# A change to a kernel

A Trainium2 kernel in raw Bass. Each change is traced through the code before it is run; then its result is given, and at the end why.

## The inputs

From the reference program:

~~~python
D_MODEL = 1024
BATCH = 1
SEQ = 256
DEPTH = 2
N_META = 16
D_CONV = 512
CONV_A_WIDTH = 3
DN_HEADS = 4
DN_HEAD_DIM = 128
DN_DIM = DN_HEADS * DN_HEAD_DIM
DN_CONV_WIDTH = 4
DN_CHUNK = 64
D_MIX = D_CONV + DN_DIM
IN_DIM = 3 * D_CONV + 4 * DN_DIM + 2 * DN_HEADS
SWA_HEADS = 16
SWA_KV_HEADS = 4
SWA_HEAD_DIM = 64
SWA_WINDOW = 128
SWA_BLOCK = 128
D_FF = 2816
FFN_CONV_WIDTH = 3
EPS = 1e-6
N_EVEN = (DEPTH + 1) // 2
N_ODD = DEPTH // 2
N_HEADS = 16
HEAD_DIM = D_MODEL // N_HEADS
D_FF_2 = 4 * D_MODEL
N_MIXERS = 2
N_A_LAYERS = (DEPTH + 1) // 2
N_B_LAYERS = DEPTH // 2
NUM_BUCKETS = 32
MAX_DISTANCE = 128
MOBA_BLOCK = 256
MOBA_TOPK = 3
MOBA_Q_CHUNK = 64
DSA_Q_LORA = 256
DSA_KV_LORA = 256
IDX_HEADS = 8
IDX_DIM = 64
DSA_TOPK_MAX = 256
DSA_Q_CHUNK = 128
DSA_IN_DIM = DSA_Q_LORA + DSA_KV_LORA + IDX_DIM + IDX_HEADS
NEG = -1e30
_drawn_inputs = setup_inputs
def setup_inputs(seed=0):
    out = dict(first_inputs(seed))
    for name, value in second_inputs(seed + 1).items():
        if name != "x":
            out[name + "_2"] = value
    return out
def setup_inputs(seed=0):
    import zlib
    import numpy as np
    out = dict(_drawn_inputs(seed))
    spreads = {}
    factors = {'swa_q_norm_w': 5.555,
     'swa_k_norm_w': 5.458,
     'swa_sinks': 8.0,
     'dsa_g_q_2': 3.002,
     'dsa_g_kv_2': 4.969}
    for name, (base, spread) in spreads.items():
        noise = np.random.default_rng([zlib.crc32(name.encode()), seed]).standard_normal(out[name].shape)
        drawn = base * np.exp(spread * noise) if base else spread * noise
        out[name] = __import__('jax').numpy.asarray(drawn.astype(out[name].dtype))
    for name, factor in factors.items():
        out[name] = (out[name] * factor).astype(out[name].dtype)
    return out
~~~

## The kernel

This version passes the check below. Parts that the changes do not touch are left out, as marked.

~~~python
from contextlib import ExitStack
import numpy as np
import concourse.bass as bass
from concourse import mybir
F32 = mybir.dt.float32
F32R = mybir.dt.float32r
ALU = mybir.AluOpType
ACT = mybir.ActivationFunctionType
AX_X = mybir.AxisListType.X
P = 128
D = 1024
KD = D // P
META = 16
SEQ = 256
T = META + SEQ
DFF = 2816
DFF2 = 4096
GATES = DFF // P
# ... lines 19 to 27 left out
LINEARS = (
    ("mix_in", 29, KD, 1, 1), ("mix_out", 8, KD, 1, 1),
    ("up0", 2 * GATES, KD, 1, 1), ("down0", 8, GATES, 2, 1),
    ("swa_in", 12, KD, 1, 1), ("swa_out", 8, KD, 1, 1),
    ("up1", 2 * GATES, KD, 1, 1), ("down1", 8, GATES, 2, 1),
    ("moba_in", 24, KD, 1, 1), ("moba_out", 8, KD, 1, 1),
    ("mlp_up0", DFF2 // P, KD, 1, 1), ("mlp_down0", 8, DFF2 // P, 4, 1),
    ("dsa_in", 6, KD, 1, 1), ("dsa_q", 12, 2, 1, 4), ("dsa_k", 8, 2, 1, 4), ("dsa_v", 2, KD, 1, 1),
    ("dsa_out", 8, KD, 1, 1),
    ("mlp_up1", DFF2 // P, KD, 1, 1), ("mlp_down1", 8, DFF2 // P, 4, 1),
# ... lines 38 to 59 left out
class Linear:
    def __init__(self, name, tiles, chunks, per_tile, per_piece, piece0, tile0):
        self.name, self.tiles, self.chunks = name, tiles, chunks
        self.per_tile, self.per_piece = per_tile, per_piece
        self.piece0, self.tile0 = piece0, tile0
        self.pieces = tiles * per_tile // per_piece
        self.width = chunks * per_piece // per_tile * P
def plan():
    out, piece, tile = {}, 0, 0
    for name, tiles, chunks, per_tile, per_piece in LINEARS:
        out[name] = Linear(name, tiles, chunks, per_tile, per_piece, piece, tile)
        piece += out[name].pieces
        tile += tiles
    return out, piece
LIN, NPIECES = plan()
WIDTHS = [lin.width for lin in LIN.values() for _ in range(lin.pieces)]
IN_UP = 3
def build(nc, x_t, weights, params_d, consts_d, rel_scratch, out_t):
    ctx = ExitStack()
    with ctx:
        sems = {}
        def S(name):
            if name not in sems:
                sems[name] = ctx.enter_context(nc.semaphore(name))
            return sems[name]
        base = (nc.sbuf_base + 31) // 32 * 32
        words = (nc.sbuf_usable_end - base) // 4 // 8 * 8
        ctx.enter_context(nc.sbuf_tensor("slab", [P, words], F32))
        top, where = [0], {}
        def place(at, name, shape, dt=F32):
            n = 1
            for s in shape[1:]:
                n *= s
            assert at + n <= words, (name, at + n, words)
            return nc.alloc_sbuf_tensor_at(name, shape, dt, offset=base + 4 * at), at + (n + 7) // 8 * 8
        def sb(name, shape, dt=F32):
            at = top[0]
            t, top[0] = place(at, name, shape, dt)
            where[t.name] = at
            return t
        raw = sb("raw", [P, RING, SLOT])
        w_hi = sb("w_hi", [P, RING, SLOT], F32R)
        w_lo = sb("w_lo", [P, RING, SLOT], F32R)
        h = sb("h", [P, KD, T])
        x_hi = sb("x_hi", [P, KD, T], F32R)
        x_lo = sb("x_lo", [P, KD, T], F32R)
        y_hi = sb("y_hi", [P, KD, T], F32R)
        y_lo = sb("y_lo", [P, KD, T], F32R)
        prm = sb("prm", [P, NPARAM])
        cst = sb("cst", [P, NCONST])
        rstd = sb("rstd", [P, T])
        std = sb("std", [P, T])
        sq = sb("sq", [P, T])
        acc = sb("acc", [P, T])
        eps = sb("eps", [P, 2])
        gb = sb("gb", [P, 2, IN_UP + T])
        cb = sb("cb", [P, 2, T])
        sg = sb("sg", [P, 2, T])
        vr = sb("vr", [P, 2, T])
        av = sb("av", [P, 2, T])
        small = sb("small", [P, 64])
        relv = sb("relv", [HEADS, VLEN])
        u_at = top[0]
        u_end = words
        a2, _ = place(u_at, "a2", [P, GATES, 2, T], F32R)
        m2, _ = place(u_at, "m2", [P, DFF2 // P, 2, SEQ], F32R)
        x2, _ = place(where[x_hi.name], "x2", [P, 2, KD, T], F32R)
        def U(specs, at):
            out = []
            for name, shape in specs:
                t, at = place(at, name, shape)
                out.append(t)
            assert at <= u_end, (specs[-1][0], at, u_end)
            return out
        def sb_alias(name, shape, over):
            return place(where[over.name], name, shape)[0]
        def C(name, n=P):
            a, w = CONST_AT[name]
            return cst[0:n, a:a + w]
        def prm_col(name, j=0, n=P):
            a = PARAM_AT[name][0] + j
            return prm[0:n, a:a + 1] if isinstance(a, int) else prm[0:n, bass.ds(a, 1)]
        bank = [ctx.enter_context(nc.psum_tensor(f"bank{i}", [P, 512], F32)) for i in range(8)]
        ident = C("ident")
        block = ctx.enter_context(nc.Block())
        landed = [S(f"landed{i}") for i in range(RING)]
        hi_ready = S("hi_ready")
        lo_ready = S("lo_ready")
        piece_used = S("piece_used")
        evac_done = S("evac_done")
        x_hi_ready, x_lo_ready = S("x_hi_ready"), S("x_lo_ready")
        y_hi_ready, y_lo_ready = S("y_hi_ready"), S("y_lo_ready")
        a_ready, a_hi_ready, a_lo_ready = S("a_ready"), S("a_hi_ready"), S("a_lo_ready")
        acc_done, ms_done, std_done, rstd_done = (S("acc_done"), S("ms_done"), S("std_done"),
                                                  S("rstd_done"))
        loaded = S("loaded")
        part_loaded = [S(f"part_loaded{i}") for i in range(KD // 2)]
        eps_set = S("eps_set")
        dve_own, act_own, pool_own = S("dve_own"), S("act_own"), S("pool_own")
        out_done = S("out_done")
        NORMS = {"mix_in": 0, "up0": 1, "swa_in": 2, "up1": 3, "moba_in": 4, "mlp_up0": 5,
                 "dsa_in": 6, "mlp_up1": 7, "final": 8}
        Y0 = {"mix_out": 0, "swa_out": 8, "moba_out": 16, "dsa_q": 24, "dsa_out": 28}
        A0 = {"down0": 0, "down1": GATES, "mlp_down0": 2 * GATES,
              "mlp_down1": 2 * GATES + DFF2 // P}
        PAIR0 = {"up0": 0, "up1": GATES}
        PART0 = {"dsa_q": 0, "dsa_k": 9}
        ACT0 = {"up0": 0, "up1": GATES, "mlp_up0": 2 * GATES, "mlp_up1": 2 * GATES + DFF2 // P}
        NORM_W = {"mix_in": ("attn_w", 0), "up0": ("ffn_w", 0), "swa_in": ("attn_w", 8),
                  "up1": ("ffn_w", 8), "moba_in": ("ln_attn", 0), "mlp_up0": ("ln_mlp", 0),
                  "dsa_in": ("ln_attn", 8), "mlp_up1": ("ln_mlp", 8)}
        RESID = {"mix_out": "up0", "down0": "swa_in", "swa_out": "up1", "down1": "moba_in",
                 "moba_out": "mlp_up0", "mlp_down0": "dsa_in", "dsa_out": "mlp_up1",
                 "mlp_down1": "final"}
        ORDER = [name for name, *_ in LINEARS]
# ... lines 175 to 181 stand in the diff
            if name == "swa_out" or (name == "up1" and t % 2 == 0):
                return META - LAG, SEQ + LAG
            return (META, SEQ) if name in SECOND or name in ("up1", "down1") else (0, T)
        def inputs(name, c, t=0):
            a, n = cols(name, t)
            if name in NORMS:
                return x_hi[:, c, a:a + n], x_lo[:, c, a:a + n]
            if name in ("down0", "down1"):
                return a2[:, c, 0, a:a + n], a2[:, c, 1, a:a + n]
            if name in ("mlp_down0", "mlp_down1"):
                return m2[:, c, 0, :], m2[:, c, 1, :]
            if name == "dsa_k":
                c += 2
            return y_hi[:, c, a:a + n], y_lo[:, c, a:a + n]
        def both_parts(name, c):
            if name in NORMS:
                return x2[:, :, c, META:T]
            return a2[:, c, :, META:T] if name == "down1" else m2[:, c, :, :]
        def at_piece(g, i=0, step=0):
            assert step % RING == 0
            return g % RING, g // RING + 1 + i * (step // RING)
        fin = sb_alias("fin", [P, KD, SEQ], y_hi)
        last_sq = sb_alias("last_sq", [P, SEQ], cb)
        f_std, f_rec = small[:, 0:2], small[:, 2:4]
        F_GROUPS = ((0, 3), (3, 3), (6, 1), (7, 1))
        def act_round(act, g, i=0, step=RING):
            if g >= END_PIECE:
                return
            slot, turn = at_piece(g, i, step)
            act.wait_ge(landed[slot], 16 * (g // RING + 1) + i * (16 * step // RING))
            if g >= RING:
                act.wait_ge(piece_used, g - RING + 1 + i * step)
            nc.scalar.activation(w_hi[:, slot, 0:WIDTHS[g]], raw[:, slot, 0:WIDTHS[g]],
                                 ACT.Copy).then_inc(hi_ready, 1)
        def dve_rest(dve, g, i=0, step=RING):
            if g >= END_PIECE:
                return
            slot, _ = at_piece(g, i, step)
            dve.wait_ge(hi_ready, g + 1 + i * step)
            nc.vector.tensor_tensor(w_lo[:, slot, 0:WIDTHS[g]], raw[:, slot, 0:WIDTHS[g]],
                                    w_hi[:, slot, 0:WIDTHS[g]].bitcast(F32),
                                    ALU.subtract).then_inc(lo_ready, 1)
        def wait_tile(eng, lin, t, i=0, step=0):
            if lin.per_piece > 1 and t % lin.per_piece < lin.per_piece - 1:
                inner = PART0[lin.name] + t // lin.per_piece * (lin.per_piece - 1) + t % lin.per_piece + 1
                eng.wait_ge(S("part_done"), inner)
                return
            pieces = (t // lin.per_piece + 1) * lin.per_tile
            eng.wait_ge(piece_used, lin.piece0 + pieces + i * (step * lin.per_tile // lin.per_piece))
        def tile_bank(lin, t):
            if lin is LIN["mix_in"] and t >= Q0:
                return bank[t % 2]
            if lin in (LIN["swa_in"], LIN["moba_in"]):
                return bank[(lin.tile0 + t) % 2]
            return bank[(lin.tile0 + t) % BANKS]
        def pe_tile(pe, lin, t, i=0, step=0, ready=None, part=None):
            a, n = cols(lin.name, t)
            out = tile_bank(lin, t)[:, 0:n]
            pair = tile_bank(lin, t)[:, 0:2 * n] if merged(lin, t) else None
            part = part or (0, lin.chunks)
            if part[0] == 0 and lin.tile0 + t >= BANKS:
                two = lin in (LIN["swa_in"], LIN["moba_in"]) or (lin is LIN["mix_in"] and t >= Q0)
                behind = 2 if two else BANKS
                pe.wait_ge(evac_done, lin.tile0 + t - behind + 1 + i * step)
# ... lines 246 to 268 left out
        def norm_sum(pe, name):
            k = NORMS[name]
            a, n = (META, SEQ) if name in SECOND or name == "final" else (0, T)
# ... lines 272 to 274 left out
        def pe_linear(pe, name, tiles=None):
# ... lines 276 to 278 left out
                if name in NORMS:
                    pe.wait_ge(x_lo_ready, 8 * NORMS[name] + c + 1)
                elif name in A0:
                    pe.wait_ge(a_lo_ready, A0[name] + c + 1)
                elif name == "dsa_k":
                    pe.wait_ge(y_lo_ready, Y0["dsa_q"] + 2 + c + 1)
                else:
                    pe.wait_ge(y_lo_ready, Y0[name] + c + 1)
            begun, chunk = {"mix_out": (3, MIX_EARLY), "swa_out": (2, SWA_EARLY), "moba_out": (3, MOBA_EARLY),
                            "dsa_out": (3, DSA_EARLY)}.get(name, (0, 0))
            for t in range(begun):
                pe_tile(pe, lin, t, ready=ready if t == 0 else None, part=(chunk, KD))
            for t in range(begun, min(4, tiles)):
                pe_tile(pe, lin, t, ready=ready if t == 0 else None)
                if t == 0 and name in NORMS:
                    norm_sum(pe, name)
            rounds = tiles // 4 - 1
            if lin.per_piece == 1 and rounds > 0:
                with pe.Fori(0, rounds) as i:
                    for t in range(4):
                        pe_tile(pe, lin, 4 + t, i, 4)
                rest = range(4 * (rounds + 1), tiles)
            else:
                rest = range(4, tiles)
            for t in rest:
                pe_tile(pe, lin, t)
        def act_std(act, name):
            k = NORMS[name]
            n = SEQ if name in SECOND or name == "final" else T
            act.wait_ge(ms_done, k + 1)
            nc.scalar.activation(std[:, 0:n], bank[4][:, 0:n], ACT.Sqrt, bias=eps[:, 0:1],
                                 scale=1.0 / D).then_inc(std_done, 1)
        def dve_rstd(dve, name):
            k = NORMS[name]
            n = SEQ if name in SECOND or name == "final" else T
            dve.wait_ge(std_done, k + 1)
            nc.vector.reciprocal(rstd[:, 0:n], std[:, 0:n]).then_inc(rstd_done, 1)
            dve.wait_ge(rstd_done, k + 1)
        def norm_w(name, c):
            p, j = NORM_W[name]
            return prm_col(p, j + c)
        def act_x_hi(act, name, c):
            nc.scalar.activation(x_hi[:, c, :], h[:, c, :], ACT.Copy,
                                 scale=norm_w(name, c)).then_inc(x_hi_ready, 1)
        def dve_x_lo(dve, name, c):
            dve.wait_ge(x_hi_ready, 8 * NORMS[name] + c + 1)
            nc.vector.scalar_tensor_tensor(out=x_lo[:, c, :], in0=h[:, c, :], scalar=norm_w(name, c),
                                           in1=x_hi[:, c, :].bitcast(F32), op0=ALU.mult,
                                           op1=ALU.subtract).then_inc(x_lo_ready, 1)
        pool_count = [0]
        def pool_link(pool, ins):
            pool_count[0] += 1
            ins.then_inc(pool_own, 1)
            pool.wait_ge(pool_own, pool_count[0])
        def pool_squares(pool, c, last):
            if c == 0:
                ins = nc.gpsimd.tensor_tensor(acc[:], h[:, c, :], h[:, c, :], ALU.mult)
            else:
                pool_link(pool, nc.gpsimd.tensor_tensor(sq[:], h[:, c, :], h[:, c, :], ALU.mult))
                ins = nc.gpsimd.tensor_tensor(acc[:], acc[:], sq[:], ALU.add)
            if c == last:
                ins.then_inc(acc_done, 1)
            else:
                pool_link(pool, ins)
        dve_count, act_count = [0], [0]
        def dve_link(dve, ins):
            dve_count[0] += 1
            ins.then_inc(dve_own, 1)
            dve.wait_ge(dve_own, dve_count[0])
        def act_link(act, ins):
            act_count[0] += 1
            ins.then_inc(act_own, 1)
            act.wait_ge(act_own, act_count[0])
        def dve_resid(dve, name):
            lin = LIN[name]
            nxt = RESID[name]
            a, n = cols(name)
            for t in range(lin.tiles):
                short = lin.per_tile == 1
                if not short:
                    for q in range(lin.per_tile):
                        dve_rest(dve, lin.piece0 + t * lin.per_tile + q + AHEAD)
                wait_tile(dve, lin, t)
                if merged(lin, t):
                    dve_link(dve, nc.vector.tensor_tensor(h[:, t, a:a + n], tile_bank(lin, t)[:, n:2 * n],
                                                          h[:, t, a:a + n], ALU.add))
                nc.vector.tensor_tensor(h[:, t, a:a + n], tile_bank(lin, t)[:, 0:n], h[:, t, a:a + n],
                                        ALU.add).then_inc(evac_done, 1)
                if short and t < lin.tiles - 1:
                    dve_rest(dve, lin.piece0 + t + AHEAD)
# ... lines 369 to 374 left out
        def act_resid(act, name):
            lin = LIN[name]
            for t in range(lin.tiles):
# ... lines 378 to 380 left out
                act.wait_ge(evac_done, lin.tile0 + t + 1)
                if RESID[name] != "final":
                    act_x_hi(act, RESID[name], t)
                else:
                    if t == KD - 1:
                        nc.scalar.activation(last_sq[:], h[:, t, META:T], ACT.Square).then_inc(S("last_squared"), 1)
                    nc.scalar.activation(fin[:, t, :], h[:, t, META:T], ACT.Copy,
# ... lines 388 to 390 left out
        def pool_resid(pool, name):
            lin = LIN[name]
            for t in range(lin.tiles - (RESID[name] == "final")):
                pool.wait_ge(evac_done, lin.tile0 + t + 1)
# ... lines 395 to 408 left out
        def dve_gated(dve, name):
            lin = LIN[name]
            p0 = PAIR0[name]
            a0 = ACT0[name]
            c0 = cols(name, 1)[0]
            def product(j, i):
                dve.wait_ge(S("silu_done"), p0 + j + 1 + 2 * i)
                dve.wait_ge(evac_done, lin.tile0 + 2 * j + 2 + 4 * i)
                nc.vector.tensor_tensor(av[:, j % 2, c0:], sg[:, j % 2, c0:], vr[:, j % 2, c0:],
# ... lines 418 to 423 left out
            def slot_a(j, i):
# ... lines 425 to 431 left out
                nc.vector.tensor_tensor(gb[:, j % 2, IN_UP + g0:], tile_bank(lin, 2 * j)[:, 0:n], rstd[:, g0:],
                                        ALU.mult).then_inc(evac_done, 1)
            def slot_b(j, i):
# ... lines 435 to 437 left out
                nc.vector.scalar_tensor_tensor(out=cb[:, j % 2, c0:], in0=g[:, IN_UP - 1 + c0:IN_UP - 1 + T],
                                               scalar=conv_w(name, 1, j + 2 * i), in1=cb[:, j % 2, c0:],
                                               op0=ALU.mult, op1=ALU.add).then_inc(S("tap2_done"), 1)
                wait_tile(dve, lin, 2 * j + 1, i, 4)
                nc.vector.tensor_tensor(vr[:, j % 2, c0:], tile_bank(lin, 2 * j + 1)[:, 0:T - c0], rstd[:, c0:],
                                        ALU.mult).then_inc(evac_done, 1)
                dve.wait_ge(S("tap2_done"), p0 + j + 1 + 2 * i)
                nc.vector.scalar_tensor_tensor(out=cb[:, j % 2, c0:], in0=g[:, IN_UP - 2 + c0:IN_UP - 2 + T],
                                               scalar=conv_w(name, 0, j + 2 * i), in1=cb[:, j % 2, c0:],
                                               op0=ALU.mult, op1=ALU.add).then_inc(S("conv_done"), 1)
# ... lines 448 to 452 left out
        def act_gated(act, name):
            lin = LIN[name]
            p0 = PAIR0[name]
            a0 = ACT0[name]
            c0 = cols(name, 1)[0]
            def high(j, i):
                act.wait_ge(a_ready, p0 + j + 1 + 2 * i)
                nc.scalar.activation(a2[:, j + 2 * i, 0, c0:], av[:, j % 2, c0:],
                                     ACT.Copy).then_inc(a_hi_ready, 1)
# ... lines 462 to 467 left out
            def slot_b(j, i):
                act_round(act, lin.piece0 + 2 * j + 1 + AHEAD, i, 4)
                act.wait_ge(evac_done, lin.tile0 + 2 * j + 1 + 4 * i)
                nc.scalar.activation(cb[:, j % 2, c0:], gb[:, j % 2, IN_UP + c0:], ACT.Copy,
# ... lines 472 to 474 left out
            def silu(j, i):
                act.wait_ge(S("conv_done"), p0 + j + 1 + 2 * i)
                nc.scalar.activation(sg[:, j % 2, c0:], cb[:, j % 2, c0:],
# ... lines 478 to 492 left out
        state, _ = place(xm_at, "state", [P, 2, 4, P])
        oT = place(where[y_hi.name] + 4 * T, "oT", [P, 4, T])[0]
        rr, at = place(where[y_lo.name] + 4 * T, "rr", [P, 512])
        vn, _ = place(at, "vn", [P, 512])
# ... lines 497 to 546 left out
        def dve_mix(dve, name):
# ... lines 548 to 550 left out
            def evict(t, dst, n=P):
                wait_tile(dve, lin, t)
                nc.vector.tensor_tensor(dst, tile_bank(lin, t)[0:n, 0:T], rstd[0:n, :],
# ... lines 554 to 558 left out
            def conv(u, between=None):
                g = gb[:, u % 2, :]
                dve.wait_ge(S("mix_tap3"), u + 1)
                for tap, done in ((2, S("mix_tap2")), (1, S("mix_tap1")), (0, S("mix_conv"))):
                    nc.vector.scalar_tensor_tensor(
                        out=cb[:, u % 2, :], in0=g[:, tap:tap + T], scalar=dn_w(tap, u),
                        in1=cb[:, u % 2, :], op0=ALU.mult, op1=ALU.add).then_inc(done, 1)
# ... lines 566 to 574 left out
            def gate_in(j):
                evict(GLU0 + 3 * j, vr[:, 0, :])
            def gate_val(j):
                evict(GLU0 + 3 * j + 1, vr[:, 1, :])
            def gate_conv(j):
                dve.wait_ge(S("glu_tap"), j + 1)
                for tap in (1, 0):
                    dve_link(dve, nc.vector.scalar_tensor_tensor(
                        out=cb[:, j % 2, :], in0=gb[:, j % 2, 1 + tap:1 + tap + T],
                        scalar=prm_col("conv_a", tap * 4 + j), in1=cb[:, j % 2, :],
                        op0=ALU.mult, op1=ALU.add))
            def gate_out(j):
                t = GLU0 + 3 * j + 2
                evict(t, sg[:, 0, :])
                dve.wait_ge(evac_done, lin.tile0 + t + 1)
                nc.vector.tensor_tensor(av[:, j % 2, :], cb[:, j % 2, :], sg[:, 0, :],
# ... lines 591 to 643 left out
            def state_of(n):
# ... lines 645 to 647 left out
                for hd in range(4):
# ... lines 649 to 651 left out
                    else:
                        ins = nc.vector.scalar_tensor_tensor(
                            out=state[:, n, hd, :], in0=state[:, n - 1, hd, :], scalar=glast[:, n, hd:hd + 1],
                            in1=SU[:, hs], op0=ALU.mult, op1=ALU.add)
                ins.then_inc(S("state_ready"), 1)
            def residual(n):
# ... lines 658 to 660 left out
                for hd in range(4):
                    hs = slice(hd * P, (hd + 1) * P)
                    ins = nc.vector.scalar_tensor_tensor(
                        out=rr[0:c, hs], in0=KS[0:c, hs], scalar=negc[0:c, n, hd:hd + 1],
                        in1=bv[0:c, n, hs], op0=ALU.mult, op1=ALU.add)
# ... lines 666 to 702 left out
            dve.wait_ge(evac_done, lin.tile0 + BA + 1)
            nc.vector.tensor_scalar(g3[0:4, :], braw[0:4, :], prm_col("dt_bias", 0, 4), 0.0, ALU.add,
# ... lines 705 to 711 left out
            nc.vector.tensor_tensor(relv[:], bank[7][0:HEADS, 0:VLEN], C("future", HEADS),
                                    ALU.add).then_inc(S("rel_ready"), 1)
# ... lines 714 to 719 left out
            dve_link(dve, nc.vector.tensor_tensor(g3[0:4, :], g3[0:4, :], g2[0:4, :], ALU.add))
            dve_link(dve, nc.vector.tensor_scalar(g3[0:4, :], g3[0:4, :], small[0:4, 0:1], -1.0,
                                                  ALU.mult, ALU.mult))
            for t0, c in CH:
                nc.vector.tensor_tensor_scan(ba[0:4, t0:t0 + c], C("ones", 4)[:, 0:1].to_broadcast([4, c]),
                                             g3[0:4, t0:t0 + c], 0.0, ALU.mult,
                                             ALU.add).then_inc(S("rows_ready"), 1)
# ... lines 727 to 821 left out
        def act_mix(act, name):
# ... lines 823 to 825 left out
            def tap3(u):
                act.wait_ge(evac_done, lin.tile0 + CONV_TILES[u] + 1)
                if u > 1:
                    act.wait_ge(S("mix_silu"), u - 1)
                nc.scalar.activation(cb[:, u % 2, :], gb[:, u % 2, IN_UP:], ACT.Copy,
                                     scale=dn_w(3, u)).then_inc(S("mix_tap3"), 1)
            def silu(u):
                f = CONV_ROWS[u]
                act.wait_ge(S("mix_conv"), u + 1)
                nc.scalar.activation(qkv[:, f, :], cb[:, u % 2, :], ACT.Silu).then_inc(S("mix_silu"), 1)
            def glu_tap(j):
# ... lines 837 to 839 left out
                nc.scalar.activation(cb[:, j % 2, :], gb[:, j % 2, IN_UP:], ACT.Copy,
                                     scale=prm_col("conv_a", 8 + j)).then_inc(S("glu_tap"), 1)
            def rows(dst, banks, n, count, factor):
                c = CH[n][1]
                act.wait_ge(S("rows_done"), count)
                for hd in range(4):
                    hs = slice(hd * P, (hd + 1) * P)
                    ins = nc.scalar.activation(dst[0:c, n, hs], banks[n][0:c, hs], ACT.Copy,
                                               scale=cexp[0:c, n, factor + hd:factor + hd + 1])
                ins.then_inc(S("rows_read"), 1)
            def x_rows(n):
                c = CH[n][1]
                act.wait_ge(p_done[n], 1)
                nc.scalar.activation(xm_of(n)[0:c, 0:4 * c], INV[n][0:c, 0:4 * c],
                                     ACT.Copy).then_inc(p_ready[n], 1)
            def p_copy(level, n):
                c = CH[n][1]
                act.wait_ge(p_done[n], level)
                if n:
                    if level < 7:
                        for r in HALVES:
                            ins = nc.scalar.activation(quarter(p_of(n)[r, 0:4 * c], level, r.start // 64, 0),
                                                       packed_half(INV[n][r, 0:2 * c], level, r.start // 64), ACT.Copy)
                    else:
                        ins = nc.scalar.activation(half(p_of(n)[64:128, 0:4 * c], 7, 0),
                                                   packed(INV[n][64:128, 0:2 * c], 7), ACT.Copy)
                    ins.then_inc(p_ready[n], 1)
                    return
                nc.scalar.activation(half(p_of(n)[0:c, 0:4 * c], level, 0), packed(INV[n][0:c, 0:2 * c], level),
                                     ACT.Copy).then_inc(p_ready[n], 1)
# ... lines 870 to 876 left out
            def new_values(n):
# ... lines 878 to 881 left out
                nc.scalar.activation(vn[0:c, :], VN[0:c, :], ACT.Copy).then_inc(S("vn_ready"), 1)
            def outputs(n):
# ... lines 884 to 886 left out
                nc.scalar.activation(oT[:, :, t0:t0 + c], o, ACT.Copy).then_inc(S("o_ready"), 1)
# ... lines 888 to 910 left out
            act.wait_ge(evac_done, lin.tile0 + BA + 1)
# ... lines 912 to 922 left out
            act_link(act, nc.scalar.activation(colsb[0:META, 0, :], cols_ps[0:META, 0, 0:4], ACT.Copy))
            act_link(act, nc.scalar.activation(colsb[:, 1:3, :], cols_ps[:, 1:3, 0:4], ACT.Copy))
# ... lines 925 to 951 left out
            for k in range(4):
                act.wait_ge(evac_done, lin.tile0 + Z_TILES[k] + 1)
# ... lines 954 to 1015 left out
            for n, (t0, c) in enumerate(CH):
                act.wait_ge(S("on_out"), n + 1)
                nc.scalar.activation(y_hi[:, 4:8, t0:t0 + c], zs[:, :, t0:t0 + c], ACT.Copy).then_inc(
                    *((S("on_hi"), 1) if n < 2 else (y_hi_ready, 4)))
        def y_high(act, name, c, y, count, a=0, n=T):
            act.wait_ge(S("y_ready"), count)
            nc.scalar.activation(y_hi[:, c, a:a + n], y, ACT.Copy).then_inc(y_hi_ready, 1)
        def pool_mix(pool, name):
# ... lines 1024 to 1034 left out
            def glu(j):
                pool.wait_ge(evac_done, LIN[name].tile0 + GLU0 + 3 * j + 2)
                nc.gpsimd.tensor_tensor(gb[:, j % 2, IN_UP:], vr[:, 0, :], vr[:, 1, :],
# ... lines 1038 to 1086 left out
        def pe_mix(pe, name):
# ... lines 1088 to 1249 left out
            pe.wait_ge(evac_done, lin.tile0 + 9)
# ... lines 1251 to 1358 left out
            pe.wait_ge(evac_done, lin.tile0 + GLU0 + 11)
# ... lines 1360 to 1363 left out
        class Pairs:
            def __init__(self, name, y, wa, wb, first, extra, q, k, v, bias_a, bias_b, scale, tiles,
# ... lines 1366 to 1375 left out
                self.s = {k: S(f"pair_{k}") for k, _ in signals}
                self.before = {k: paired.get(k, 0) for k, _ in signals}
# ... lines 1378 to 1427 left out
        def pair_reduce(dve, at, p):
            for j in range(2):
# ... lines 1430 to 1437 left out
                for (x, c0, w), src, bias in zip(at.parts(), (0, at.wa), (at.bias_a(u), at.bias_b(u))):
                    nc.vector.tensor_tensor_reduce(
                        out=at.slot(u)[:, c0:c0 + w], in0=at.score_bank(u)[:, src:src + w], in1=bias,
                        scale=at.scale(u, x), scalar=GONE if at.extra else -GONE, op0=ALU.add,
# ... lines 1442 to 1468 left out
        def pair_low(dve, at, p):
            dve.wait_ge(y_hi_ready, Y0[at.y] + p + 1)
            nc.vector.tensor_tensor(y_lo[:, p, META:T], at.out(p)[:, 0:SEQ],
# ... lines 1472 to 1484 left out
        def pair_copies(act, at, p):
            for j in range(2):
                at.wait(act, "turned", 2 * p + j + 1)
                nc.scalar.activation(at.pt[:, p % 2, j, :], TURN_BANKS[j][:, 0:3 * P],
                                     ACT.Copy).then_inc(at.s["pt"], 1)
        def pair_high(act, at, p):
            at.wait(act, "o", p + 1)
            nc.scalar.activation(y_hi[:, p, META:T], at.out(p)[:, 0:SEQ], ACT.Copy).then_inc(y_hi_ready, 1)
# ... lines 1493 to 1512 left out
        SWA0 = LIN["swa_in"].tile0
# ... lines 1514 to 1517 left out
        def dve_swa(dve, name):
            lin = LIN[name]
            def tile(t):
                wait_tile(dve, lin, t)
                nc.vector.tensor_tensor(qs[:, SWA_AT[t], :], tile_bank(lin, t)[:, 0:T], rstd[:],
# ... lines 1523 to 1563 left out
            def meta_norm():
                dve.wait_ge(S("meta_act"), 2)
                dve_link(dve, nc.vector.tensor_reduce(mst[:, 2, :], heads, AX_X, ALU.add))
                dve_link(dve, nc.vector.tensor_tensor(mst[:, 2, :], mst[:, 2, :], mst[:, 1, :], ALU.add))
# ... lines 1568 to 1592 left out
        def act_swa(act, name):
            lin = LIN[name]
            def squares_mean(t):
                act.wait_ge(S("rq_sum"), t + 1)
                nc.scalar.activation(msm[:, 2 * t:2 * t + 2], bank[7][0:META, 64 + 2 * t:66 + 2 * t], ACT.Copy,
                                     bias=EPS, scale=1.0 / HD).then_inc(S("ms_ready"), 1)
                nc.scalar.activation(msv[:, 4 * t:4 * t + 4], bank[7][:, 4 * t:4 * t + 4], ACT.Copy, bias=EPS,
# ... lines 1600 to 1611 left out
            nc.scalar.activation(vrow[:].rearrange("p c v -> p (c v)"), bank[6][:],
                                 ACT.Copy).then_inc(S("swa_act"), 1)
            act.wait_ge(S("swa_pe"), 5)
            act.wait_ge(S("swa_zeroed"), 5)
            for j in range(2):
                nc.scalar.activation(vmbd[HD * j:HD * j + META, :, HD * j:HD * (j + 1)],
                                     bank[5][HD * j:HD * j + META, 0:2 * P].rearrange("p (f v) -> p f v", f=2)[
                                         :, :, HD * j:HD * (j + 1)], ACT.Copy).then_inc(S("swa_act"), 1)
            act_round(act, lin.piece0 + 5 + AHEAD)
            for p in range(SWA_STEPS):
                if p:
                    pair_copies(act, swa, p - 1)
                    act.wait_ge(S("firsts_turned"), p)
                    nc.scalar.activation(ptx[:, (p - 1) % 2, :], bank[7][:, 2 * P:4 * P],
                                         ACT.Copy).then_inc(S("firsts_copied"), 1)
# ... lines 1627 to 1643 left out
                if p == 7:
                    act.wait_ge(S("meta_pe"), 2)
                    nc.scalar.activation(ptm[:], META_OUT[:, 0:P], ACT.Copy).then_inc(S("meta_act"), 1)
                    act.wait_ge(S("meta_pe"), 3)
                    nc.scalar.activation(y_hi[:, :, 0:META],
                                         META_OUT[:, P:2 * P].rearrange("p (t q) -> p t q", q=META),
                                         ACT.Copy).then_inc(S("meta_act"), 1)
# ... lines 1651 to 1781 left out
        qm, vrow_m, sm_m, pt_m, st_m = U([
            ("qm", [P, 24, SEQ]), ("vrow_m", [P, 2, D]), ("sm_m", [P, 4, 3 * P]),
# ... lines 1784 to 1793 left out
        def load_bias(act, dst, u0, n, done):
            act.dma_start(dst[:, u0:u0 + n, :], bass.AP(rel_scratch.tensor, P - 1 + u0 * P * VLEN,
                                                        [[VLEN - 1, P], [P * VLEN, n], [1, 2 * P]])
                          ).then_inc(done, 16)
        def dve_moba(dve, name):
            lin = LIN[name]
            def tile(t):
                wait_tile(dve, lin, t)
                dst, n = qm[:, 8 * (t % 3) + t // 3, :], SEQ
                if t % 3 == 0:
                    nc.vector.scalar_tensor_tensor(out=dst, in0=tile_bank(lin, t)[:, 0:n],
                                                   scalar=HD ** -0.5, in1=rstd[:, 0:n], op0=ALU.mult,
                                                   op1=ALU.mult).then_inc(evac_done, 1)
                else:
                    nc.vector.tensor_tensor(dst, tile_bank(lin, t)[:, 0:n], rstd[:, 0:n],
# ... lines 1809 to 1832 left out
        def act_moba(act, name):
# ... lines 1834 to 1840 left out
            for p in range(HEADS // 2):
# ... lines 1842 to 1846 left out
                nc.scalar.activation(vrow_m[:, :, p * P:(p + 1) * P],
                                     bank[7][:, 0:SEQ].rearrange("p (c k) -> p c k", c=2),
                                     ACT.Copy).then_inc(S("mv_ready"), 1)
# ... lines 1850 to 1857 left out
        def pe_moba(pe, name):
            lin = LIN[name]
            out = LIN["moba_out"]
            def value_turn(p):
                pe.wait_ge(evac_done, lin.tile0 + 3 * p + 3)
                if p:
                    pe.wait_ge(S("mv_ready"), p)
                for c in range(2):
                    tr = nc.tensor.transpose(bank[7][:, c * P:(c + 1) * P],
                                             qm[:, 16 + p, c * P:(c + 1) * P], ident)
                tr.then_inc(S("mv_turned"), 1)
            def early(c):
                pe.wait_ge(y_lo_ready, Y0["moba_out"] + c + 1)
            pe_linear(pe, name, 3)
            for p in range(HEADS // 2):
                t = 3 * p + 3
                pe.wait_ge(evac_done, lin.tile0 + 3 * p + 2)
                pair_scores(pe, moba, p)
                value_turn(p)
                if t < lin.tiles:
                    pe_tile(pe, lin, t)
                    pe_tile(pe, lin, t + 1)
                    pair_turn(pe, moba, p)
                    pe_tile(pe, lin, t + 2)
                    pe.wait_ge(S("mv_ready"), p + 1)
                    pair_values(pe, moba, p)
                else:
                    pe_tile(pe, out, 0, ready=early, part=(0, MOBA_EARLY))
                    moba.wait(pe, "max", 2 * HEADS)
                    pe_tile(pe, out, 1, part=(0, MOBA_EARLY))
                    pair_turn(pe, moba, p)
                    pe_tile(pe, out, 2, part=(0, 4))
                    pe.wait_ge(S("mv_ready"), p + 1)
                    pair_values(pe, moba, p)
                    pe_tile(pe, out, 2, part=(4, MOBA_EARLY))
        def mlp_rounds(eng, lin, slot):
            for t in range(4):
                slot(t, 0)
            with eng.Fori(0, lin.tiles // 4 - 1) as i:
                for t in range(4, 8):
# ... lines 1898 to 1903 stand in the diff
                                        m2[:, t + 4 * i, 0, :].bitcast(F32),
                                        ALU.subtract).then_inc(a_lo_ready, 1)
            def slot(t, i):
# ... lines 1907 to 1930 stand in the diff
                                     ACT.Square).then_inc(a_hi_ready, 1)
            mlp_rounds(act, lin, slot)
            squares(lin.tiles - 1, 0)
        (ds_, qq, kk, vrow_d, bias_d, sm_d, pt_d, st_d) = U([
            ("ds_", [P, 6, SEQ]), ("qq", [P, 12, SEQ]), ("kk", [P, 8, SEQ]), ("vrow_d", [P, 2, D]),
            ("bias_d", [P, HEADS, 2 * P]), ("sm_d", [P, 6, 3 * P]), ("pt_d", [P, 2, 2, 3 * P]),
            ("st_d", [P, HEADS, 8])], u_at)
        sm_at = u_at + 26 * SEQ + 2 * D + HEADS * 2 * P
        sqd, _ = place(sm_at + 18 * P, "sqd", [P, 4, SEQ])
        rl, _ = place(sm_at, "rl", [P, 4, 3 * P])
        score = sb_alias("score", [P, 3 * P], vr)
        pick = place(where[av.name], "pick", [P, 3 * P], F32R)[0]
        ident_r = place(where[sg.name], "ident_r", [P, P], F32R)[0]
        head_w = small[:, 8:24]
        top8 = small[:, 24:40]
        c_std, c_rec = small[:, 40:44], small[:, 44:48]
        DSA_EARLY = 5
        dsa = Pairs(
            "dsa", "dsa_out", 2 * P, P, 0, 0,
            lambda p, r, g: qq[r, p, P * g:P * (g + 1)],
            lambda p, r, g: kk[r, p, 0:P * (g + 1)],
            lambda p, j, chunk: vrow_d[:, chunk, (2 * p + j) * HD:(2 * p + j + 1) * HD],
            lambda u: bias_d[:, u, :], lambda u: bias_d[:, u, P:2 * P], lambda u, x: -1.0,
            (sm_d, pt_d, st_d), 6, ((bank[0], bank[1]), (bank[2], bank[3])), (bank[6], bank[7]), True)
        def dve_dsa(dve, name):
            lin, q, k, v = LIN[name], LIN["dsa_q"], LIN["dsa_k"], LIN["dsa_v"]
            def reciprocals(g):
                dve.wait_ge(S("c_std_ready"), g + 1)
                nc.vector.reciprocal(c_rec[:, 2 * g:2 * g + 2],
                                     c_std[:, 2 * g:2 * g + 2]).then_inc(S("c_rec_ready"), 1)
            def normed(g):
                dve.wait_ge(S("c_spread"), g + 1)
                for f in (2 * g, 2 * g + 1):
                    nc.vector.scalar_tensor_tensor(
                        out=ds_[:, f, :], in0=ds_[:, f, :], scalar=prm_col("g_kv" if g else "g_q", f % 2),
                        in1=bank[5 - g][:, 0:SEQ], op0=ALU.mult, op1=ALU.mult).then_inc(S("c_ready"), 1)
            def low(g):
                for f in (2 * g, 2 * g + 1):
# ... lines 1969 to 1973 left out
            for t in range(6):
# ... lines 1975 to 1978 left out
                nc.vector.tensor_tensor(ds_[:, t, :], tile_bank(lin, t)[:, 0:SEQ], rstd[:, 0:SEQ],
# ... lines 1980 to 1982 left out
                if t == 4:
                    dve.wait_ge(evac_done, lin.tile0 + 2)
# ... lines 1985 to 1988 left out
            for t in range(4):
                wait_tile(dve, q, t)
                nc.vector.tensor_copy(qq[:, 8 + t, :], tile_bank(q, t)[:, 0:SEQ]).then_inc(evac_done, 1)
# ... lines 1992 to 1999 left out
            for hd in range(8):
                dve.wait_ge(S("relu_done"), hd + 1)
                for x, (c0, w, w0) in enumerate(groups):
# ... lines 2003 to 2005 left out
                    nc.vector.scalar_tensor_tensor(
                        out=score[:, c0:c0 + w], in0=rl[:, hd % 4, c0:c0 + w],
                        scalar=head_w[:, w0 + hd:w0 + hd + 1], in1=prev, op0=ALU.mult,
                        op1=ALU.add).then_inc(S("score_done"), 1)
            dve_rest(dve, v.piece0)
            for r in range(TOPK // 8):
                if r == 0:
                    dve_rest(dve, v.piece0 + 1)
                for x, (c0, w, _) in enumerate(groups):
# ... lines 2015 to 2019 left out
                for x, (c0, w, _) in enumerate(groups):
# ... lines 2021 to 2037 left out
        def act_dsa(act, name):
# ... lines 2039 to 2043 left out
            def high(g):
                for f in (2 * g, 2 * g + 1):
                    act.wait_ge(S("c_ready"), f + 1)
                    nc.scalar.activation(y_hi[:, f, META:T], ds_[:, f, :], ACT.Copy).then_inc(y_hi_ready, 1)
            def keep(lin, t, dst, scale=1.0):
                wait_tile(act, lin, t)
                nc.scalar.activation(dst, tile_bank(lin, t)[:, 0:SEQ], ACT.Copy,
# ... lines 2051 to 2074 left out
            act.wait_ge(evac_done, q.tile0 + 4)
# ... lines 2076 to 2094 left out
            for b in range(4):
                ins = nc.scalar.activation(vrow_d[:, b // 2, 512 * (b % 2):512 * (b % 2 + 1)], bank[4 + b][:],
                                           ACT.Copy)
# ... lines 2098 to 2106 left out
        def pool_dsa(pool, name):
            lin = LIN[name]
            for f in range(4):
                pool.wait_ge(evac_done, lin.tile0 + f + 1)
                nc.gpsimd.tensor_tensor(sqd[:, f, :], ds_[:, f, :], ds_[:, f, :],
                                        ALU.mult).then_inc(S("sqd_ready"), 1)
        def pe_dsa(pe, name):
# ... lines 2114 to 2152 left out
            pe.wait_ge(evac_done, lin.tile0 + 6)
# ... lines 2154 to 2160 left out
            pe.wait_ge(evac_done, q.tile0 + 4)
# ... lines 2162 to 2192 left out
            pe.wait_ge(evac_done, k.tile0 + 8)
# ... lines 2194 to 2197 left out
            pe.wait_ge(evac_done, v.tile0 + 2)
# ... lines 2199 to 2216 left out
        def dve_final(dve):
            dve.wait_ge(std_done, NORMS["final"] + 1)
            nc.vector.reciprocal(f_rec, f_std).then_inc(rstd_done, 1)
            dve.wait_ge(S("fin_scaled"), KD)
            dve.wait_ge(S("f_spread"), 1)
            for c, n in F_GROUPS:
                nc.vector.tensor_tensor(fin[:, c:c + n, :], fin[:, c:c + n, :],
                                        bank[6][:, 0:SEQ].unsqueeze(1).to_broadcast([P, n, SEQ]),
# ... lines 2225 to 2241 left out
        for nm in ORDER:
# ... lines 2243 to 2252 left out
            elif nm in ("mlp_up0", "mlp_up1"):
# ... lines 2254 to 2261 left out
        def _(sp):
# ... lines 2263 to 2268 left out
            for name in ORDER:
                lin = LIN[name]
                g = lin.piece0
                if lin is LIN["mix_in"]:
                    load(lin, g)
                    for c in range(0, KD, 2):
# ... lines 2275 to 2305 left out
        def _(act):
# ... lines 2307 to 2309 left out
            for c in range(KD):
# ... lines 2311 to 2314 left out
            for c in range(KD):
# ... lines 2316 to 2320 left out
        def _(dve):
# ... lines 2322 to 2326 left out
            for c in range(KD):
# ... lines 2328 to 2331 left out
            dve.wait_ge(S("x_squared"), KD)
            dve_link(dve, nc.vector.tensor_tensor(sqb[:, 0:4, :], sqb[:, 0:4, :], sqb[:, 4:8, :], ALU.add))
            dve_link(dve, nc.vector.tensor_tensor(sqb[:, 0:2, :], sqb[:, 0:2, :], sqb[:, 2:4, :], ALU.add))
            nc.vector.tensor_tensor(acc[:], sqb[:, 0, :], sqb[:, 1, :], ALU.add).then_inc(acc_done, 1)
# ... lines 2336 to 2340 left out
        def _(pe):
# ... lines 2342 to 2345 left out
        def _(pool):
            for name in ORDER:
                SECTIONS["pool"][name](pool, name)
def rel_bucket(dist):
# ... lines 2350 to 2353 left out
    return np.where(dist < exact, dist, np.minimum(large, BUCKETS - 1))
def constants():
# ... lines 2356 to 2383 left out
    put("future", np.broadcast_to(np.where(dist < 0, NEG, 0.0)[None, :], (HEADS, VLEN)))
    for name, q0, n in (("swa1", META + P, T), ("swa0", META, META + P)):
        rel = q0 + np.arange(P)[:, None] - np.arange(n)[None, :]
        keep = (np.arange(n)[None, :] < META) | ((rel >= 0) & (rel < P))
        put(name, np.where(keep, 0.0, NEG))
    m = np.arange(META)
    put("meta", np.where(m[:, None] >= m[None, :], 0.0, NEG))
    put("causal", np.where(np.arange(2 * P)[None, :] <= P + np.arange(P)[:, None], 0.0, NEG))
    return out
def blocks(w, name):
    lin = LIN[name]
# ... lines 2395 to 2405 left out
def lay_out(a):
# ... lines 2407 to 2430 left out
    qkv_w = a["moba_w_qkv_2"][0].reshape(D, 3, KD, P).transpose(0, 2, 1, 3)
# ... lines 2432 to 2466 left out
    x_t = np.ascontiguousarray(h0.T).reshape(KD, P, T)
    return x_t, weights, prm
def kernel(**inputs):
# ... lines 2470 to 2478 left out
    out = nc.dram_tensor("out", (KD, P, SEQ), F32, kind="ExternalOutput").ap()
    build(nc, ap["x_t"], {k: ap[f"w_{k}"] for k in weights}, ap["prm"], ap["cst"], rel, out)
    r = run_bass_kernel_spmd(nc, [arrays], core_ids=[0])
    return r.results[0]["out"].reshape(D, SEQ).T[None]
~~~

## The check

Each version is built for the chip and then run in the instruction-level simulator with its race detector on. The run must end, and the outputs must be finite and agree with the reference within bounds. A version can fail by a data race, a semaphore race, a deadlock, NaN or inf, wrong values, a read of memory that it has not written, or a refusal by the build. The simulator fills memory that was never written with NaN and refuses most reads of bytes that still belong to an earlier tile.

## Change 1, to the kernel above

~~~diff
--- before.py
+++ after.py
@@ -175,7 +175,7 @@
         END_PIECE = LIN[ORDER[-1]].piece0 + LIN[ORDER[-1]].pieces
         SECOND = set(name for name, *_ in LINEARS[8:])
         LAG = 2
-        MERGED = ("down1", "mlp_down0", "mlp_down1")
+        MERGED = ("down1", "mlp_down0", "mlp_down1", "mlp_up0", "mlp_up1")
         def merged(lin, t):
             return lin.name in MERGED and (lin.name not in RESID or t < lin.tiles - 1)
         def cols(name, t=0):
@@ -1898,6 +1898,7 @@
                     slot(t, i)
         def dve_mlp(dve, name):
             lin = LIN[name]
+            u0 = ACT0[name] - ACT0["mlp_up0"]
             def low(t, i):
                 dve.wait_ge(a_hi_ready, ACT0[name] + t + 1 + 4 * i)
                 nc.vector.tensor_tensor(m2[:, t + 4 * i, 1, :], av[:, t % 2, 0:SEQ],
@@ -1907,24 +1908,31 @@
                 dve_rest(dve, lin.piece0 + t + AHEAD, i, 4)
                 if t == 0:
                     dve_rstd(dve, name)
-                wait_tile(dve, lin, t, i, 4)
-                nc.vector.scalar_tensor_tensor(out=vr[:, t % 2, 0:SEQ], in0=tile_bank(lin, t)[:, 0:SEQ],
-                                               scalar=0.0, in1=rstd[:, 0:SEQ], op0=ALU.max,
-                                               op1=ALU.mult).then_inc(evac_done, 1)
+                dve.wait_ge(S("half_ready"), u0 + t + 1 + 4 * i)
+                nc.vector.tensor_tensor(cb[:, t % 2, 0:SEQ], tile_bank(lin, t)[:, 0:SEQ], cb[:, t % 2, 0:SEQ],
+                                        ALU.add).then_inc(evac_done, 1)
                 if t:
                     low(t - 1, i)
+                dve.wait_ge(evac_done, lin.tile0 + t + 1 + 4 * i)
+                nc.vector.scalar_tensor_tensor(out=vr[:, t % 2, 0:SEQ], in0=cb[:, t % 2, 0:SEQ],
+                                               scalar=0.0, in1=rstd[:, 0:SEQ], op0=ALU.max,
+                                               op1=ALU.mult).then_inc(S("relu_ready"), 1)
             mlp_rounds(dve, lin, slot)
             low(lin.tiles - 1, 0)
         def act_mlp(act, name):
             lin = LIN[name]
+            u0 = ACT0[name] - ACT0["mlp_up0"]
             def slot(t, i):
                 act_round(act, lin.piece0 + t + AHEAD, i, 4)
                 if t == 0:
                     act_std(act, name)
                 else:
                     squares(t - 1, i)
+                wait_tile(act, lin, t, i, 4)
+                nc.scalar.activation(cb[:, t % 2, 0:SEQ], tile_bank(lin, t)[:, SEQ:2 * SEQ],
+                                     ACT.Copy).then_inc(S("half_ready"), 1)
             def squares(t, i):
-                act.wait_ge(evac_done, lin.tile0 + t + 1 + 4 * i)
+                act.wait_ge(S("relu_ready"), u0 + t + 1 + 4 * i)
                 nc.scalar.activation(av[:, t % 2, 0:SEQ], vr[:, t % 2, 0:SEQ],
                                      ACT.Square).then_inc(S("mlp_sq"), 1)
                 nc.scalar.activation(m2[:, t + 4 * i, 0, :], vr[:, t % 2, 0:SEQ],
~~~

### Trace

1. Hunks in order.
- `MERGED` gains `mlp_up0` and `mlp_up1`, so `merged` is true for all their tiles (neither is in `RESID`). `pe_tile` then takes `pair = tile_bank(lin, t)[:, 0:2 * n]`.
- `dve_mlp` gains `u0`.
- The DVE slot drops `wait_tile` and the direct relu from PSUM. It now waits on `half_ready`, adds bank columns 0:SEQ into `cb[t%2]` (incrementing `evac_done`), runs `low(t-1)`, waits on its own `evac_done`, then forms relu times `rstd` into `vr` (incrementing `relu_ready`).
- `act_mlp` gains `u0`. Its slot ends with `wait_tile` and a copy of bank columns SEQ:2*SEQ into `cb[t%2]`, incrementing `half_ready`.
- `squares` waits on `relu_ready` instead of `evac_done`.

2. Shape of the merged tile. Both names are past index 8 of `LINEARS`, so they are in `SECOND` and `cols` gives (16, 256). The pair is 512 fp32 columns, or 2048 bytes. The Trainium skill, on the PSUM page, puts one bank at 2 KiB per partition and one matmul output at no more than one bank. The pair fits exactly.

3. Is the moving operand right? `both_parts` for a name in `NORMS` returns `x2[:, :, c, META:T]`. `x2` is placed at `where[x_hi.name]` with shape [P, 2, 8, 272]. `x_hi` takes 8*272 = 2176 words, already a multiple of 8, and `x_lo` is the next `sb`. So index 1 of `x2` begins 2176 words on, which is `x_lo`. Dim 0 stays the partition, the dtype is F32R, and the count is 2*256 = 512. The `NORMS` branch addresses the right bytes.

4. Are those bytes written before tile 0? `ready` in `pe_linear` waits `x_lo_ready >= 8*NORMS + c + 1`. `dve_x_lo` itself waited for `x_hi_ready` of that chunk, so both parts of the chunk stand behind one wait. Later tiles come after tile 0 on the PE queue. The body of the merged branch in `pe_tile` is left out; `down1` and the `mlp_down` linears use it. Those have `per_tile` 2 and 4 against 1 here, and the printed lines show nothing tied to that number.

5. The sum. DVE adds columns 0:SEQ and columns SEQ:2*SEQ, the same two halves that `dve_resid` adds for a merged tile (`n:2*n`, then `0:n`). Then `max(cb, 0) * rstd` is what the old line computed from a complete sum. Copy applies no bias or factor. Values agree.

6. Semaphore bases. `ACT0["mlp_up0"]` is 2*GATES = 44 and `ACT0["mlp_up1"]` is 44+32 = 76, so `u0` is 0 and 32. Each linear has 32 tiles, each giving one `half_ready` and one `relu_ready`.
- First: tile 0 waits for 1.
- Loop: `mlp_rounds` runs t = 4..7 with i = 0..6. At t = 5, i = 2 the tile is 13 and the wait is `u0 + 5 + 1 + 8 = 14`.
- Last: t = 7, i = 6 gives tile 31 and value 32. The tail `squares(31, 0)` waits for `relu_ready` 32.
- In `mlp_up1`, tile 0 waits for 33, the first increment of that linear.

Each new semaphore has a single incrementing engine, so another engine's increment cannot stand in.

7. Removed DVE `wait_tile`: does DVE still read its bank after PE? ACT does `wait_tile(act, lin, t, i, 4)`, then copies, and the copy increments `half_ready`. DVE waits for that, so the PE write is ordered before the DVE read through ACT. `piece_used` is the same count with the same step for ACT.

8. Bank conflict between ACT and DVE. The PSUM page states that two engines touching one bank and quadrant at once collide, even reading disjoint columns. ACT reads columns 256:512 and DVE reads 0:256 of the same bank. DVE's read waits `half_ready` for this very tile, and the increment rides on the ACT instruction, so the reads follow one another. ACT's next copy is of tile t+1, whose bank is the next one under `(lin.tile0 + t) % BANKS`. The value of `BANKS` is left out.

9. Bank reuse by PE. `pe_tile` waits `evac_done >= tile0 + t - BANKS + 1`. The increment now sits on the DVE add, which itself follows ACT's copy. Both readers are therefore done before PE overwrites the bank. `mlp_down` tiles get the same protection.

10. `cb` hazards.
- ACT write for tile t against DVE's relu read for tile t-2: ACT runs `squares(t-1)` first, which waits `relu_ready` for tile t-1, later than t-2 on DVE. For t = 2 that is value 2, after relu of tiles 0 and 1. At t = 4, i = 0 it is value 4.
- DVE add then DVE relu on the same `cb`: the VectorE page warns that same-engine read-after-write is not made safe by the DRAIN. `dve.wait_ge(evac_done, lin.tile0 + t + 1 + 4*i)` waits for the add's own completion.
- First write at tile 0: what of older users of `cb`? ACT passes `act_std` first, waiting `ms_done`; tile 0 itself follows `x_lo_ready` from DVE. `last_sq` aliases `cb` but is written only in `mlp_down1`, after `squares(31)`. The printed aliases `score` on `vr`, `pick` on `av` and `ident_r` on `sg` miss `cb`. Aliases in omitted lines cannot be read.

11. `vr` and `av`. Relu t writes `vr[t%2]`, last read by ACT's two Squares of tile t-2. DVE has just done `low(t-1)`, waiting `a_hi_ready` through tile t-1, so those are complete. `squares(t)` writes `av[t%2]`, read by `low(t-2)`. That ran in DVE slot t-1 and was ahead of relu t-1, while `squares(t)` waits for relu t. `low(t)` needs both Squares of tile t: its `a_hi_ready` is on the second, after the first on ACT.

12. Could the new order deadlock? Tile 0: ACT does `act_round` and `act_std`. `act_std` needs `norm_sum`, which PE issues after tile 0 without awaiting any evacuation of tile 0. DVE's `dve_rstd` needs `std_done`, given before ACT's copy. Then copy, add, relu.
Tile 1: ACT does `act_round`, `squares(0)` after `relu_ready` 1, and copy 1. DVE does add 1, `low(0)` (from `squares(0)`, already ahead of copy 1), and relu 1.
Tile 31 repeats this. `dve_rest` in slot t needs only ACT's `act_round` at the front of ACT's slot t, and that sits after relu t-2. No cycle appears.

13. Operand rules. The add has one PSUM and one SBUF input; relu has two SBUF inputs starting at partition 0; ACT reads fp32 PSUM into SBUF. GpSimd touches none of it. There are no new buffers, only two semaphores.

14. Weighing. No fault was found. The riskiest access is ACT reading the upper half of a bank that DVE also reads; `dve.wait_ge(S("half_ready"), u0 + t + 1 + 4 * i)` closes it. The `cb` reuse is closed by `squares(t - 1, i)` standing before the copy. What remains open is the omitted merged branch and `BANKS`. The forecast is that the version passes.

Verdict before the run: it passes the check (chance of passing: 88 in 100).

### Result

The version read memory that it had not written, or went out of bounds.

~~~text
RuntimeError: Attempt to read data for sbuf tensor x2_73 (id: 31) accessed memory that's potentially conflicting with
  - x_hi_53 (line 94, 
~~~

## Trying a fix

The message refuses a read through `x2` because the bytes still belong to `x_hi`, the tensor allocated at line 94; the rest is cut. `x2` is placed over `x_hi` and `x_lo`, as step 3 found, but an address does not transfer ownership. `act_x_hi` writes through `x_hi` and `dve_x_lo` through `x_lo`; no printed line writes through `x2`. Before the change no merged name was in `NORMS`, so `both_parts` never returned `x2`. The longer `MERGED` makes `mlp_up0` read it. The repair must write and read these names' parts through `x2`, including the subtraction in `dve_x_lo` and the single-part operands from `inputs`. Switching by name keeps other linears on `x_hi` and `x_lo`, whose left-out uses cannot be read. `mlp_up1` has the same slip and is mended too.

~~~diff
--- before.py
+++ after.py
@@ -183,8 +183,12 @@
                 return META - LAG, SEQ + LAG
             return (META, SEQ) if name in SECOND or name in ("up1", "down1") else (0, T)
+        def x_part(name, part, c):
+            if name in MERGED:
+                return x2[:, part, c, :]
+            return (x_hi, x_lo)[part][:, c, :]
         def inputs(name, c, t=0):
             a, n = cols(name, t)
             if name in NORMS:
-                return x_hi[:, c, a:a + n], x_lo[:, c, a:a + n]
+                return x_part(name, 0, c)[:, a:a + n], x_part(name, 1, c)[:, a:a + n]
             if name in ("down0", "down1"):
                 return a2[:, c, 0, a:a + n], a2[:, c, 1, a:a + n]
@@ -319,10 +323,10 @@
             return prm_col(p, j + c)
         def act_x_hi(act, name, c):
-            nc.scalar.activation(x_hi[:, c, :], h[:, c, :], ACT.Copy,
+            nc.scalar.activation(x_part(name, 0, c), h[:, c, :], ACT.Copy,
                                  scale=norm_w(name, c)).then_inc(x_hi_ready, 1)
         def dve_x_lo(dve, name, c):
             dve.wait_ge(x_hi_ready, 8 * NORMS[name] + c + 1)
-            nc.vector.scalar_tensor_tensor(out=x_lo[:, c, :], in0=h[:, c, :], scalar=norm_w(name, c),
-                                           in1=x_hi[:, c, :].bitcast(F32), op0=ALU.mult,
+            nc.vector.scalar_tensor_tensor(out=x_part(name, 1, c), in0=h[:, c, :], scalar=norm_w(name, c),
+                                           in1=x_part(name, 0, c).bitcast(F32), op0=ALU.mult,
                                            op1=ALU.subtract).then_inc(x_lo_ready, 1)
         pool_count = [0]
~~~

Each chunk of `mlp_up0` and `mlp_up1` is now written whole through `x2` in both parts before `both_parts` reads it, and `dsa_in` takes the bytes back by writing `x_hi` and `x_lo` whole. Addresses, semaphores and space are unchanged. The remaining risks are a left-out line that names `x_hi` directly for these linears, and a fault in the merged path or the `cb` handoff that the stop hid. Passing is likely. Chance of passing: 84 in 100.

The patched version passed the check.

The run confirms the ownership reading and, in the simulator, that the merged tiles and the `cb` handoff of change 1 hold; the patched version was not run on a chip. The patch moves no byte and adds no wait: `x_part` only renames operands, so it quiets the check over the same program. It gives up nothing of the change. No hunk ran alone, and the printed lines show no other place to mend.

## Why change 1 failed

The deciding rule is the check's own: most reads of bytes that still belong to an earlier tile are refused, this one through `x2` among them, and two tensors laid over the same bytes count as two owners. What protected the lines before the change was that `MERGED` held no name in `NORMS`, so the alias stood idle.

By the code only the checker objects: 8*272 = 2176 words separate the halves, so the alias names the right bytes within its row, and `x_lo_ready` follows `x_hi_ready`. The SBUF page takes partitions from dim 0 and later dims as steps along the partition, which this pattern obeys. A chip was not run.

The trace in hindsight. Steps 3 and 4 together stopped short of the fault. Step 3 closed with "addresses the right bytes", and step 4 asked "Are those bytes written before tile 0?" and closed it with `x_lo_ready`. The address and the order are both right. What was assumed is that bytes written under two names may be read under a third. A search for writers of `x2`, and a comparison of the old `MERGED` with `NORMS`, would have shown a view that the merged path had not yet used.

Step 14 therefore ranked the wrong access as riskiest. The bank sharing and `cb` order that it weighed were not what the message reports, and the patched version passed with both unchanged. The recounts of 44, 76, 32 and the 2048-byte bank hold.

To carry over. When a change first activates a read through an alias tensor, check that the bytes were written under that same name, besides checking address and order. A view that already stands in the passing code is no evidence unless a path that ran reached it.
